# A change to a kernel

A Trainium2 kernel in raw Bass. Each change is traced through the code before it is run; then its result is given, and at the end why.

## The inputs

From the reference program:

~~~python
D_MODEL = 2048
BATCH = 1
SEQ = 256
DEPTH = 1
RET_HEADS = 8
RET_DK = 128
RET_DV = 256
RET_CHUNK = 128
ROPE_BASE = 10000.0
SWA_Q_HEADS = 16
SWA_KV_HEADS = 4
SWA_HEAD_DIM = 64
SWA_WINDOW = 128
SWA_BLOCK = 128
D_FF = 5632
CONV_WIDTH = 3
RMS_EPS = 1e-6
RET_QK_W = RET_HEADS * RET_DK
RET_V_W = RET_HEADS * RET_DV
SWA_Q_W = SWA_Q_HEADS * SWA_HEAD_DIM
SWA_KV_W = SWA_KV_HEADS * SWA_HEAD_DIM
IN_WIDTHS = (RET_QK_W, RET_QK_W, RET_V_W, RET_V_W, SWA_Q_W, SWA_KV_W, SWA_KV_W, D_MODEL, D_MODEL)
IN_WIDTH = sum(IN_WIDTHS)
IN_SPLITS = tuple(int(s) for s in np.cumsum(IN_WIDTHS)[:-1])
kernel_name = "hybrid_retention_swa_sink_convffn"
_drawn_inputs = setup_inputs
def setup_inputs(seed: int = 0) -> dict:
    key = jax.random.key(seed)
    ks = jax.random.split(key, 16)
    f = jnp.float32
    L = DEPTH
    def nrm(k, shape, scale):
        return jax.random.normal(k, shape, f) * scale
    return {
        "x": jax.random.normal(ks[0], (BATCH, SEQ, D_MODEL), f),
        "g_pre_mix": 1.0 + nrm(ks[1], (L, D_MODEL), 0.02),
        "w_in": nrm(ks[2], (L, D_MODEL, IN_WIDTH), D_MODEL ** -0.5),
        "w_ret_o": nrm(ks[3], (L, RET_V_W, D_MODEL), RET_V_W ** -0.5),
        "w_swa_o": nrm(ks[4], (L, SWA_Q_W, D_MODEL), SWA_Q_W ** -0.5),
        "w_out": nrm(ks[5], (L, D_MODEL, D_MODEL), D_MODEL ** -0.5),
        "swa_sinks": nrm(ks[6], (L, SWA_Q_HEADS), 0.5),
        "g_post_mix": 1.0 + nrm(ks[7], (L, D_MODEL), 0.02),
        "g_pre_ffn": 1.0 + nrm(ks[8], (L, D_MODEL), 0.02),
        "w_up": nrm(ks[9], (L, D_MODEL, 2 * D_FF), D_MODEL ** -0.5),
        "conv_w": nrm(ks[10], (L, CONV_WIDTH, 2 * D_FF), CONV_WIDTH ** -0.5),
        "conv_b": nrm(ks[11], (L, 2 * D_FF), 0.01),
        "w_down": nrm(ks[12], (L, D_FF, D_MODEL), D_FF ** -0.5),
        "g_post_ffn": 1.0 + nrm(ks[13], (L, D_MODEL), 0.02),
    }
def setup_inputs(seed=0):
    import zlib
    import numpy as np
    out = dict(_drawn_inputs(seed))
    spreads = {}
    factors = {'swa_sinks': 5.094,
     'g_post_mix': 3.433,
     'g_pre_ffn': 3.452,
     'conv_b': 6.883,
     'g_post_ffn': 4.806}
    for name, (base, spread) in spreads.items():
        noise = np.random.default_rng([zlib.crc32(name.encode()), seed]).standard_normal(out[name].shape)
        drawn = base * np.exp(spread * noise) if base else spread * noise
        out[name] = __import__('jax').numpy.asarray(drawn.astype(out[name].dtype))
    for name, factor in factors.items():
        out[name] = (out[name] * factor).astype(out[name].dtype)
    return out
~~~

## The kernel

This version passes the check below. Parts that the changes do not touch are left out, as marked.

~~~python
from contextlib import ExitStack
import numpy as np
import concourse.bass as bass
from concourse import mybir
ALU = mybir.AluOpType
ACT = mybir.ActivationFunctionType
AX = mybir.AxisListType
F32 = mybir.dt.float32
F32R = mybir.dt.float32r
I32 = mybir.dt.int32
P = 128
D_MODEL = 2048
SEQ = 256
TT = SEQ // P
KT = D_MODEL // P
RET_HEADS, RET_DK, RET_DV = 8, 128, 256
SWA_HEADS, SWA_KV, SWA_DH, WINDOW = 16, 4, 64, 128
D_FF = 5632
EPS = 1e-6
NB = 512
CHUNK = 2048
HALF = CHUNK // 2
RAW_SLOTS = 4
# ... lines 24 to 28 left out
RV_AT = RK_AT + RET_HEADS * RET_DK
SQ_AT = RV_AT + RET_HEADS * RET_DV
RG_AT = SQ_AT + SWA_HEADS * SWA_DH
GR_AT = RG_AT + RET_HEADS * RET_DV
GS_AT = GR_AT + D_MODEL
PROJ_W = GS_AT + D_MODEL
PROJ_BLOCKS = PROJ_W // NB
G_MERGE = PROJ_BLOCKS
G_OUT = G_MERGE + 6
G_UP = G_OUT + 4
UP_GROUPS = D_FF // 256
G_DOWN = G_UP + UP_GROUPS
DOWN_GROUPS = D_FF // (4 * P)
GROUPS = G_DOWN + DOWN_GROUPS
H_MERGE, H_OUT, H_UP, H_DOWN = (8 * g for g in (G_MERGE, G_OUT, G_UP, G_DOWN))
FF_TILES = D_FF // P
FILL_H = 0
FILL_SWA = FILL_H + KT // 2
# ... lines 47 to 54 stand in the diff
    with ExitStack() as ctx:
        base = (nc.sbuf_base + 31) // 32 * 32
        def place(name, shape, dt, at):
            return nc.alloc_sbuf_tensor_at(name, shape, dt, offset=base + at)
        def sem(name):
            return ctx.enter_context(nc.semaphore(name))
        RAW_AT = 0
        HI_AT = RAW_AT + RAW_SLOTS * CHUNK * 4
        LO_AT = HI_AT + HALF_SLOTS * HALF * 4
        XT_AT = LO_AT + HALF_SLOTS * HALF * 4
        NAT0_AT = XT_AT + KT * 2 * SEQ * 4
        NAT1_AT = NAT0_AT + PROJ_W * 4
        X_AT = NAT1_AT + PROJ_W * 4
        SMALL_AT = X_AT + TT * D_MODEL * 4
        raw = place("raw", [P, RAW_SLOTS, CHUNK], F32, RAW_AT)
# ... lines 70 to 72 left out
        nat = place("nat", [P, TT, PROJ_W], F32, NAT0_AT)
        x_in = place("x_in", [P, TT, D_MODEL], F32, X_AT)
# ... lines 75 to 89 left out
        gain_mix = place("gain_mix", [P, D_MODEL], F32, X_AT)
        x2 = place("x2", [P, TT, D_MODEL], F32, X_AT)
        y_t = place("y_t", [P, FF_TILES, SEQ], F32, NAT0_AT)
        y_split = place("y_split", [P, 2, 4, 2, SEQ], F32R, NAT1_AT)
        gain_ffn = place("gain_ffn", [P, D_MODEL], F32, NAT1_AT + 16384)
        up_lo = place("up_lo", [P, 4, SEQ], F32, NAT1_AT + 24576)
# ... lines 96 to 101 stand in the diff
            at, size = small[0], 4 * int(np.prod(shape[1:]))
            small[0] += (size + 31) // 32 * 32
            return place(name, shape, F32, at)
        ident_sb = tile("ident_sb", [P, P])
        g_pre_sb = tile("g_pre_sb", [P, KT])
        g_ffn_sb = tile("g_ffn_sb", [P, KT])
        sinks_sb = tile("sinks_sb", [P, 2 * SWA_HEADS])
        conv_sb = tile("conv_sb", [P, 2 * FF_TILES, 4])
        x_ss = tile("x_ss", [P, TT])
# ... lines 111 to 114 left out
        swa_m = tile("swa_m", [P, 4])
        swa_neg = tile("swa_neg", [P, 4])
        swa_sd = tile("swa_sd", [P, 4])
        swa_sum = tile("swa_sum", [P, 4])
        swa_se = tile("swa_se", [P, 4])
        swa_den = tile("swa_den", [P, 4])
        swa_rden = tile("swa_rden", [P, 4])
        out_ss = tile("out_ss", [P, TT, 4])
        tot_ss = tile("tot_ss", [P, TT])
        out_rms = tile("out_rms", [P, TT])
        x2_ss = tile("x2_ss", [P, TT])
        x2_rms = tile("x2_rms", [P, TT])
        down_ss = tile("down_ss", [P, TT, 4])
# ... lines 128 to 133 stand in the diff
        small_landed = [sem(f"small_landed{i}") for i in range(5)]
        tables_landed = [sem(f"tables_landed{i}") for i in range(3)]
# ... lines 136 to 141 left out
        weights_used = sem("weights_used")
        fill_done = sem("fill_done")
# ... lines 144 to 149 stand in the diff
        pool_order = sem("pool_order")
        qk_rotated = sem("qk_rotated")
# ... lines 152 to 167 left out
        gate_tanh = sem("gate_tanh")
        ret_gated = sem("ret_gated")
# ... lines 170 to 180 stand in the diff
        taps = sem("taps")
        gelu = sem("gelu")
        y_ready = sem("y_ready")
# ... lines 184 to 189 stand in the diff
            return ps[:, fill_bank(f), :].rearrange("p (q t) -> p q t", q=2)
        def mix_view(kt, n, part):
            at = (kt % 8) * 2 * SEQ
            v = mix_t[:, kt // 8, at:at + n * 2 * SEQ].rearrange("p (q l t) -> p q l t", q=n, l=2)
# ... lines 194 to 203 left out
        def _(sp):
            xv = x.rearrange("(t p) n -> p t n", p=P)
            wv = weights.rearrange("(g j) p n -> g j p n", j=RAW_SLOTS)
            for k in range(8):
                cols, part = slice(2 * P * k, 2 * P * (k + 1)), slice(k % 2 * HALF, (k % 2 + 1) * HALF)
                sp.dma_start(x_in[:, :, cols], xv[:, :, cols]).then_inc(x_landed[k], 16)
                sp.dma_start(raw[:, k // 2, part], wv[0, k // 2][:, part]).then_inc(first_landed[k], 16)
            with sp.Fori(1, GROUPS) as g:
                for j in range(RAW_SLOTS):
                    sp.wait_ge(lo_ready, 8 * g + 2 * j - 6)
# ... lines 214 to 230 stand in the diff
                pool.dma_start(dst[:], src).then_inc(tables_landed[k], 16)
            pool.wait_ge(tables_landed[1], 16)
            pool.wait_ge(z_free, 6)
            qk = nat[:, :, RQ_AT:RV_AT].rearrange("p t (w c) -> p w t c", w=2)
            step = [0]
            def rotate(s):
                lo = qk[:, :, :, bass.ds(RET_DK * s, 64)]
                hi = qk[:, :, :, bass.ds(RET_DK * s + 64, 64)]
                for n, (half, table) in enumerate(((lo, 0), (hi, 1), (lo, 1), (hi, 0))):
                    last = pool.tensor_tensor(rot_tmp[:, n], half, rope_sb[:, table], ALU.mult)
                last.then_inc(pool_order, 1)
                pool.wait_ge(pool_order, s + 1)
# ... lines 243 to 245 left out
            def stage(s, kv, with_k):
                last = pool.tensor_copy(swa_qk[:, 0], nat[:, :, bass.ds(SQ_AT + P * s, P)])
                for a in range(2 * with_k):
                    last = pool.tensor_copy(swa_qk[:, 1, :, 64 * a:64 * a + 64],
                                            nat[:, :, bass.ds(SK_AT + SWA_DH * kv, SWA_DH)])
                last.then_inc(swa_staged, 1)
            def heads(i, first):
                for u in range(2):
# ... lines 254 to 258 left out
                    if first:
                        pool.wait_ge(z_free, 11 + u)
# ... lines 261 to 267 left out
            pool.dma_start(nat[:, :, RG_AT:GR_AT], x.rearrange("(t p) n -> p t n", p=P))\
                .then_inc(x_again_landed, 16)
            pool.wait_ge(weights_used, H_OUT)
# ... lines 271 to 276 stand in the diff
                if isinstance(g, int) and g == 0:
                    act.wait_ge(first_landed[k], 16)
                elif k % 2 == 0:
                    act.wait_ge(raw_landed[k // 2], 16 * g)
                if not (isinstance(g, int) and 8 * g + k < HALF_SLOTS):
                    act.wait_ge(weights_used, 8 * g + k - (HALF_SLOTS - 1))
                nc.scalar.activation(w_hi[:, k % HALF_SLOTS, :],
                                     raw[:, k // 2, (k % 2) * HALF:(k % 2 + 1) * HALF],
                                     ACT.Copy).then_inc(hi_ready, 1)
            def high(f, scale=1.0, gain=None):
                act.wait_ge(fill_done, f + 1)
                if gain is None:
                    nc.scalar.activation(fill_target(f, 0), pair(f), ACT.Copy, scale=scale)\
                        .then_inc(fill_hi, 1)
                    return
                kt = 2 * (f % 8) if f < FILL_H2 else 2 * (f - FILL_H2)
                for q in range(2):
                    last = nc.scalar.activation(fill_target(f, 0)[:, q, :], pair(f)[:, q, :], ACT.Copy,
                                                scale=gain[:, kt + q:kt + q + 1])
                last.then_inc(fill_hi, 1)
            def evict(m, bank):
                act.wait_ge(weights_used, 8 * m + 8)
                for t in range(TT):
# ... lines 300 to 318 stand in the diff
                    s = 2 * i + u
                    for k in range(8):
                        split_hi(2 * i + 11 + u, k)
                        if k == 3:
                            evict(2 * i + 10 + u, 2 * u)
                            act.wait_ge(ret_t_done, s + 1)
                            nc.scalar.activation(qk_t[:], ps[:, 4, :].rearrange("p (w t) -> p w t", w=2),
                                                 ACT.Copy).then_inc(ret_t_copied, 1)
                            act.wait_ge(swa_t_done, s + 1)
                            new = SEQ * (2 - u)
                            nc.scalar.activation(swa_qk_t[:].rearrange("p w t -> p (w t)")[:, 0:new],
                                                 ps[:, 5, 0:new], ACT.Copy).then_inc(swa_t_copied, 1)
# ... lines 331 to 352 left out
            for j in range(4):
                for k in range(8):
# ... lines 355 to 358 left out
                    if k == 4:
                        act.wait_ge(z_free, j + 17)
                        nc.scalar.activation(gate_t[:, j % 2], nat[:, :, RG_AT + NB * j:RG_AT + NB * (j + 1)],
                                             ACT.Tanh, scale=0.5).then_inc(gate_tanh, 1)
# ... lines 363 to 365 left out
            for n in range(4):
                for k in range(12):
                    split_hi(G_MERGE + (12 * n + k) // 8, (12 * n + k) % 8)
                    if n == 0:
                        if k == 3:
                            evict(PROJ_BLOCKS - 1, 0)
                            act.wait_ge(weights_used, H_MERGE)
                        if 3 <= k <= 6:
                            high(FILL_RET + 2 * (k - 3))
                            high(FILL_RET + 2 * (k - 3) + 1)
                    elif k in (5, 6):
                        high(FILL_MIX + 2 * (n - 1) + k - 5, scale=0.5)
                    if k == 6:
# ... lines 379 to 415 stand in the diff
            def up_group_out(i, k, bank):
                if k == 3:
# ... lines 418 to 443 stand in the diff
            act.wait_ge(y_ready, 2)
            stage_hi(0, 0)
            for k in range(8):
                split_hi(G_DOWN, k)
                up_group_out(21, k, 4)
            act.wait_ge(y_ready, UP_GROUPS)
# ... lines 450 to 457 left out
            for i in (9, 10):
                for k in range(8):
                    split_hi(G_DOWN + i, k)
# ... lines 461 to 470 stand in the diff
            def link(ins):
                ins.then_inc(order, 1)
                chain[0] = chain[0] + 1
                dve.wait_ge(order, chain[0])
            def split_lo(g, k):
                dve.wait_ge(hi_ready, 8 * g + k + 1)
                nc.vector.tensor_tensor(w_lo[:, k % HALF_SLOTS, :],
                                        raw[:, k // 2, (k % 2) * HALF:(k % 2 + 1) * HALF],
                                        w_hi[:, k % HALF_SLOTS, :].bitcast(F32), ALU.subtract)\
                    .then_inc(lo_ready, 1)
            def low(f, scale=1.0, gain=None):
                dve.wait_ge(fill_hi, f + 1)
                hi = fill_target(f, 0).bitcast(F32)
                if gain is None:
                    nc.vector.scalar_tensor_tensor(out=fill_target(f, 1), in0=pair(f), scalar=scale, in1=hi,
                                                   op0=ALU.mult, op1=ALU.subtract).then_inc(fill_lo, 1)
                    return
                kt = 2 * (f % 8) if f < FILL_H2 else 2 * (f - FILL_H2)
                for q in range(2):
                    last = nc.vector.scalar_tensor_tensor(
                        out=fill_target(f, 1)[:, q, :], in0=pair(f)[:, q, :],
# ... lines 492 to 514 stand in the diff
            with dve.Fori(1, 11) as g:
                for k in range(8):
                    split_lo(g, k)
            dve.wait_ge(tables_landed[0], 16)
            dve.wait_ge(tables_landed[2], 16)
            dve.wait_ge(small_landed[3], 16)
# ... lines 521 to 596 left out
            def merge_ret(n):
                dve.wait_ge(weights_used, H_MERGE + 12 * n + 12)
# ... lines 599 to 601 left out
                nc.vector.tensor_tensor(gr, gr, gs, ALU.add).then_inc(mixed_ready, 1)
            for n in range(4):
                for k in range(12):
# ... lines 605 to 609 left out
                    else:
                        if k == 3:
                            merge_ret(n - 1)
                        if k in (5, 6):
# ... lines 614 to 627 stand in the diff
                    if p_ == 0:
                        if k == 3:
                            merge_ret(3)
                        if k in (5, 6):
# ... lines 632 to 671 stand in the diff
                            last = nc.vector.scalar_tensor_tensor(
                                out=conv_o[:, f, :], in0=up_pad[:, f, tap:tap + SEQ],
                                scalar=conv_sb[:, bass.ds(up_tile(i, f), 1), tap], in1=conv_o[:, f, :],
                                op0=ALU.mult, op1=ALU.add)
                        if tap == 1:
                            link(last)
                    last.then_inc(taps, 1)
                if k == 7:
                    dve.wait_ge(gelu, i + 1)
# ... lines 681 to 696 stand in the diff
                                        y_split[:, par, :, 0, :].bitcast(F32), ALU.subtract)\
                    .then_inc(y_lo, 1)
# ... lines 699 to 709 left out
            for i in (9, 10):
                for k in range(8):
                    split_lo(G_DOWN + i, k)
                    if k == 4 and i == 9:
                        stage_lo(10, 0)
# ... lines 715 to 762 stand in the diff
                fill(FILL_H + b, lambda q, t: x_in[:, t, (2 * b + q) * P:(2 * b + q + 1) * P])
            pe.wait_ge(small_landed[0], 16)
            fill_x(0)
            for k in range(8):
                if k < 7:
                    fill_x(k + 1)
                products(k, k, from_xt(2 * k), 0, k == 0, k == 7, wait=(fill_lo, k + 1))
            def projection(m, k, bank):
                wait = (z_free, m) if k == 0 else None
                products(8 * m + k, k, from_xt(2 * k), bank, k == 0, k == 7, wait=wait)
# ... lines 773 to 854 left out
            for n in range(4):
                for k in range(12):
# ... lines 857 to 861 left out
                    if k == 0:
                        pe.wait_ge(*((z_free, PROJ_BLOCKS) if n == 0 else (swa_merged, n)))
                    if k == 4:
                        pe.wait_ge(*((z_free, PROJ_BLOCKS + 1) if n == 0 else (mixed_ready, n)))
                    h = H_MERGE + 12 * n + k
                    if k < 4:
                        products(h, k, lambda q, part, t: swa_xt[:, 2 * k + q, part, t * P:(t + 1) * P],
                                 2, k == 0, k == 3, wait=(fill_lo, FILL_SWA + k + 1) if n == 0 else None)
                    else:
                        products(h, k, from_xt(2 * (k - 4)), 0, k == 4, k == 11,
                                 wait=(fill_lo, FILL_RET + k - 4 + 1) if n == 0 else None)
            for p_, banks in enumerate(((2, 4), (0, 6))):
                for k in range(16):
                    group, b, e = k // 4, k // 2 % 2, k % 2
                    kt0 = 4 * group + 2 * e
                    if p_ == 0 and k in (2, 3):
                        fill_mix(FILL_MIX + 6 + k - 2)
                    if k == 0:
                        pe.wait_ge(*((swa_merged, 4) if p_ == 0 else (mixed_ready, 4)))
                    if k == 2:
                        pe.wait_ge(fill_lo, FILL_MIX + 6 + 2 * p_)
# ... lines 883 to 889 stand in the diff
                pe.wait_ge(lo_ready, 8 * i + (H_UP + k + 1))
                hi, lo = w_hi[:, k % HALF_SLOTS, :], w_lo[:, k % HALF_SLOTS, :]
                kt0 = k % 4 * 4
                for q in range(4):
                    kt = kt0 + q
                    for f in range(2):
                        o = ps[:, bank + 2 * (k // 4) + f, :]
                        cols = slice(q * 2 * P + f * P, q * 2 * P + (f + 1) * P)
                        mm(o, hi[:, cols], xt[:, kt, :, :].rearrange("p l t -> p (l t)"),
                           start=kt == 0, stop=False, skip_group_check=True)
                        ins = mm(o[:, 0:SEQ], lo[:, cols], xt[:, kt, 0, :],
# ... lines 901 to 908 stand in the diff
                if k in (1, 2):
                    fill_h2(2 * k + 2)
                    fill_h2(2 * k + 3)
# ... lines 912 to 923 stand in the diff
                        pe.wait_ge(y_lo, i + 1)
                    if first and k in (0, 4):
                        pe.wait_ge(up_free, UP_GROUPS + k // 4)
# ... lines 927 to 933 stand in the diff
                    down(2 * ii + 1 + u, 1 - u, False, False)
# ... lines 935 to 949 left out
    before = np.where(k > q, 0.0, MASKED)
    band = np.concatenate([same, before, same], axis=1).astype(np.float32)
    return np.eye(P, dtype=np.float32), decay, rope, band
# ... lines 953 to 956 left out
    order = [14, 0, 1, 2, 3, 4, 5, 6, 7, 12, 13, 8, 9, 10, 11, 15, 16, 17, 18, 19, 20, 21, 22]
# ... lines 958 to 971 left out
    ident, decay, rope, band = _tables()
# ... lines 973 to 992 left out
~~~

## The check

Each version is built for the chip and then run in the instruction-level simulator with its race detector on. The run must end, and the outputs must be finite and agree with the reference within bounds. A version can fail by a data race, a semaphore race, a deadlock, NaN or inf, wrong values, a read of memory that it has not written, or a refusal by the build. The simulator fills memory that was never written with NaN and refuses most reads of bytes that still belong to an earlier tile.

## Change 1, to the kernel above

~~~diff
--- before.py
+++ after.py
@@ -47,8 +47,10 @@
 FILL_RET = FILL_SWA + 4
 FILL_MIX = FILL_RET + KT // 2
 FILL_H2 = FILL_MIX + KT // 2
+VECTOR_PIECES = ((0, 0), (0, 1), (1, 0), (0, 2), (1, 1))
+POOL_PIECES = ((0, 3), (1, 2), (1, 3))
 MASKED = -3.0e38
-RSQRT_MAGIC = float(0x5F3759DF)
+RSQRT_MAGIC = float(0x5F3759DF - (3 << 23) - (1 << 31))
 def fill_bank(f):
     return 4 + f % 4
 def build(nc, weights, x, g_pre, g_ffn, g_post_mix, g_post_ffn, sinks, conv, ident, decay, rope, band, out):
@@ -96,6 +98,7 @@
         up_pad = place("up_pad", [P, 4, SEQ + 2], F32, NAT1_AT + 28672)
         conv_o = place("conv_o", [P, 4, SEQ], F32, NAT1_AT + 32800)
         gelu_o = place("gelu_o", [P, 2, SEQ], F32, NAT1_AT + 36896)
+        x2_rms_b = place("x2_rms_b", [P, 4, SEQ], F32, NAT1_AT + 38944)
         y_out = place("y_out", [P, TT, D_MODEL], F32, NAT1_AT + 24576)
         small = [SMALL_AT]
         def tile(name, shape):
@@ -128,6 +131,7 @@
         rs_v = tile("rs_v", [P, RET_HEADS * TT])
         rs_t = tile("rs_t", [P, RET_HEADS * TT])
         diag = place("diag", [P, TT, P], F32, NAT0_AT + RG_AT * 4 - 2048)
+        ones = place("ones", [P, P], F32, NAT0_AT + RG_AT * 4 - 1024)
         ps = ctx.enter_context(nc.psum_tensor("ps", [P, 8, NB], F32))
         x_landed = [sem(f"x_landed{i}") for i in range(8)]
         first_landed = [sem(f"first_landed{i}") for i in range(8)]
@@ -144,6 +148,7 @@
         fill_hi = sem("fill_hi")
         fill_lo = sem("fill_lo")
         order = sem("order")
+        scratch_clear = sem("scratch_clear")
         x_squared = sem("x_squared")
         x_rms_ready = sem("x_rms_ready")
         z_free = sem("z_free")
@@ -170,11 +175,14 @@
         swa_gate_tanh = sem("swa_gate_tanh")
         swa_merged = sem("swa_merged")
         mixed_ready = sem("mixed_ready")
+        last_half_tile0 = sem("last_half_tile0")
         out_squared = sem("out_squared")
-        out_scaled = sem("out_scaled")
         x2_ready = sem("x2_ready")
         x2_squared = sem("x2_squared")
         diag_ready = sem("diag_ready")
+        rms_spread = sem("rms_spread")
+        rms_copied = sem("rms_copied")
+        up_scaled = sem("up_scaled")
         up_low = sem("up_low")
         up_free = sem("up_free")
         tap0 = sem("tap0")
@@ -184,6 +192,10 @@
         y_hi = sem("y_hi")
         y_lo = sem("y_lo")
         down_squared = sem("down_squared")
+        out_rms_ready = sem("out_rms_ready")
+        piece_scaled = sem("piece_scaled")
+        pool_result = sem("pool_result")
+        pool_stored = sem("pool_stored")
         result = sem("result")
         stored = sem("stored")
         def pair(f):
@@ -214,17 +226,16 @@
                     sp.dma_start(raw[:, j, :], wv[bass.ds(g, 1), j].rearrange("a p n -> p (a n)"))\
                       .then_inc(raw_landed[j], 16)
             ov = out.rearrange("(t p) n -> p t n", p=P)
-            for t in range(TT):
-                for c in range(2):
-                    cols = slice(c * 1024, (c + 1) * 1024)
-                    sp.wait_ge(result, 2 * t + c + 1)
-                    sp.dma_start(ov[:, t, cols], y_out[:, t, cols]).then_inc(stored, 16)
-            sp.wait_ge(stored, 16 * 2 * TT)
+            for n, (t, c) in enumerate(VECTOR_PIECES):
+                cols = slice(c * NB, (c + 1) * NB)
+                sp.wait_ge(result, n + 1)
+                sp.dma_start(ov[:, t, cols], y_out[:, t, cols]).then_inc(stored, 16)
+            sp.wait_ge(stored, 16 * len(VECTOR_PIECES))
+            sp.wait_ge(pool_stored, 16 * len(POOL_PIECES))
         @block.gpsimd
         def _(pool):
-            for k, (dst, src) in enumerate(((ident_sb, ident), (g_pre_sb, g_pre), (g_ffn_sb, g_ffn),
-                                            (sinks_sb, sinks), (conv_sb, conv))):
-                pool.dma_start(dst[:], src).then_inc(small_landed[k], 16)
+            for k, (dst, src) in enumerate(((g_ffn_sb, g_ffn), (sinks_sb, sinks), (conv_sb, conv))):
+                pool.dma_start(dst[:], src).then_inc(small_landed[k + 2], 16)
             pool.wait_ge(fill_done, FILL_H + KT // 2)
             pool.wait_ge(x_rms_ready, 1)
             for k, (dst, src) in enumerate(((decay_sb, decay), (rope_sb, rope), (band_sb, band))):
@@ -271,6 +282,21 @@
             pool.dma_start(gain_mix[:], g_post_mix).then_inc(gain_mix_landed, 16)
             pool.wait_ge(fill_done, FILL_H2 + 8)
             pool.dma_start(gain_ffn[:], g_post_ffn).then_inc(gain_ffn_landed, 16)
+            pool.wait_ge(rms_copied, 1)
+            with pool.Fori(0, UP_GROUPS) as i:
+                pool.wait_ge(up_free, i + 2)
+                pool.wait_ge(taps, i)
+                pool.tensor_tensor(up_pad[:, :, 2:SEQ + 2], up_lo[:], x2_rms_b[:], ALU.mult)\
+                    .then_inc(up_scaled, 1)
+            for n, (t, c) in enumerate(POOL_PIECES):
+                cols = slice(c * NB, (c + 1) * NB)
+                pool.wait_ge(piece_scaled, n + 1)
+                if (t, c) == (1, 3):
+                    pool.tensor_tensor(y_out[:, t, cols], y_out[:, t, cols], gain_ffn[:, cols], ALU.mult)\
+                        .then_inc(pool_order, 1)
+                    pool.wait_ge(pool_order, RET_HEADS + 1)
+                pool.tensor_tensor(y_out[:, t, cols], y_out[:, t, cols], x2[:, t, cols], ALU.add)\
+                    .then_inc(pool_result, 1)
         @block.scalar
         def _(act):
             def split_hi(g, k):
@@ -300,19 +326,23 @@
                     last = nc.scalar.activation(nat[:, t, bass.ds(NB * m, NB)], ps[:, bank + t, :],
                                                 ACT.Copy, scale=x_rms[:, t:t + 1])
                 last.then_inc(z_free, 1)
+            act.dma_start(ident_sb[:], ident).then_inc(small_landed[0], 16)
+            act.dma_start(g_pre_sb[:], g_pre).then_inc(small_landed[1], 16)
+            act.wait_ge(scratch_clear, 1)
+            nc.scalar.activation(swa_m[:], swa_neg[:], ACT.Copy).then_inc(z_free, 1)
             act.wait_ge(small_landed[1], 16)
             for k in range(8):
                 high(FILL_H + k, gain=g_pre_sb)
+                if k == 7:
+                    nc.scalar.activation(nat[:, 1, GS_AT:PROJ_W], x_in[:, 1, :], ACT.Square,
+                                         accum_out=x_ss[:, 1:2]).then_inc(x_squared, 1)
                 split_hi(0, k)
-            nc.scalar.activation(nat[:, 1, GS_AT:PROJ_W], x_in[:, 1, :], ACT.Square,
-                                 accum_out=x_ss[:, 1:2]).then_inc(x_squared, 1)
-            nc.scalar.activation(swa_se[:, 0:1], g_pre_sb[:, 0:1], ACT.Copy).then_inc(z_free, 1)
-            act.wait_ge(x_rms_ready, 1)
             with act.Fori(0, 5) as i:
                 for u in range(2):
                     for k in range(8):
                         split_hi(2 * i + 1 + u, k)
                         if k == 3:
+                            act.wait_ge(x_rms_ready, 1)
                             evict(2 * i + u, 2 * u)
             with act.Fori(0, 4) as i:
                 for u in range(2):
@@ -379,37 +409,40 @@
                         act.wait_ge(z_free, PROJ_BLOCKS + 1)
                         gs = nat[:, :, GS_AT + NB * n:GS_AT + NB * (n + 1)]
                         nc.scalar.activation(gs, gs, ACT.Tanh, scale=0.5).then_inc(swa_gate_tanh, 1)
-            def squares(half, done_at, dst, banks, ss, signal):
-                act.wait_ge(weights_used, done_at)
-                for b, bank in enumerate(banks):
-                    nb = 2 * half + b
-                    for t in range(TT):
-                        nc.scalar.activation(dst(t, nb), ps[:, bank + t, :], ACT.Square,
-                                             accum_out=ss[:, t, nb:nb + 1]).then_inc(signal, 1)
-            def mixed_out(t, nb):
-                return nat[:, t, GS_AT + NB * nb:GS_AT + NB * (nb + 1)]
+            def squares(t, nb, bank):
+                nc.scalar.activation(nat[:, t, GR_AT + NB * nb:GR_AT + NB * (nb + 1)], ps[:, bank + t, :],
+                                     ACT.Square, accum_out=out_ss[:, t, nb:nb + 1]).then_inc(out_squared, 1)
             for p_ in range(2):
                 for k in range(16):
                     split_hi(G_OUT + 2 * p_ + k // 8, k % 8)
                     if p_ == 0 and k in (5, 6):
                         high(FILL_MIX + 6 + k - 5, scale=0.5)
                     if p_ == 1 and k == 3:
-                        act.wait_ge(mixed_ready, 4)
-                        squares(0, H_OUT + 16, mixed_out, (2, 4), out_ss, out_squared)
-            for k in range(4):
+                        act.wait_ge(weights_used, H_OUT + 16)
+                        for nb, bank in ((0, 2), (1, 4)):
+                            for t in range(TT):
+                                squares(t, nb, bank)
+            for k in range(2):
                 split_hi(G_UP, k)
-            squares(1, H_UP, mixed_out, (0, 6), out_ss, out_squared)
+            act.wait_ge(weights_used, H_UP - 2)
             for t in range(TT):
-                act.wait_ge(x2_ready, t + 1)
+                squares(t, 2, 0)
+            split_hi(G_UP, 2)
+            act.wait_ge(last_half_tile0, 1)
+            squares(0, 3, 6)
+            act.wait_ge(weights_used, H_UP)
+            squares(1, 3, 6)
+            split_hi(G_UP, 3)
+            act.wait_ge(small_landed[2], 16)
+            for k in range(8):
+                high(FILL_H2 + k, gain=g_ffn_sb)
+                if k in (5, 7):
+                    split_hi(G_UP, 4 + k // 7)
+            act.wait_ge(x2_ready, 4 * TT)
+            for t in range(TT):
                 nc.scalar.activation(nat[:, t, GS_AT:PROJ_W], x2[:, t, :], ACT.Square,
                                      accum_out=x2_ss[:, t:t + 1]).then_inc(x2_squared, 1)
-            act.wait_ge(small_landed[2], 16)
-            for k in range(6):
-                high(FILL_H2 + k, gain=g_ffn_sb)
-            split_hi(G_UP, 4)
-            for k in range(6, 8):
-                high(FILL_H2 + k, gain=g_ffn_sb)
-            for k in range(5, 8):
+            for k in (6, 7):
                 split_hi(G_UP, k)
             def up_tile(i, f):
                 return 2 * i + f if f < 2 else FF_TILES + 2 * i + f - 2
@@ -418,26 +451,32 @@
                     act.wait_ge(weights_used, H_UP + 8 * i + 8)
                     nc.scalar.activation(up_lo[:], ps[:, bank:bank + 4, SEQ:2 * SEQ], ACT.Copy)\
                         .then_inc(up_low, 1)
-                if k == 4:
-                    act.wait_ge(up_free, i + 2)
+                if k == 6:
+                    act.wait_ge(up_scaled, i + 1)
                     for f in range(4):
                         c = conv_sb[:, bass.ds(up_tile(i, f), 1), :]
                         last = nc.scalar.activation(conv_o[:, f, :], up_pad[:, f, 0:SEQ], ACT.Identity,
                                                     scale=c[:, 0, 0:1], bias=c[:, 0, 3:4])
                     last.then_inc(tap0, 1)
-                if k == 6:
+                if k == 7:
                     act.wait_ge(taps, i + 1)
                     nc.scalar.activation(gelu_o[:], conv_o[:, 2:4, :], ACT.Gelu_apprx_tanh)\
                         .then_inc(gelu, 1)
             act.wait_ge(small_landed[4], 16)
+            for k in range(8):
+                split_hi(G_UP + 1, k)
+                if k == 5:
+                    act.wait_ge(rms_spread, 1)
+                    for n in range(2):
+                        last = nc.scalar.activation(x2_rms_b[:, 2 * n:2 * n + 2, :],
+                                                    ps[:, 6, :].rearrange("p (f t) -> p f t", f=2), ACT.Copy)
+                    last.then_inc(rms_copied, 1)
+                up_group_out(0, k, 0)
             with act.Fori(0, 10) as ii:
                 for u in range(2):
                     for k in range(8):
-                        split_hi(2 * ii + G_UP + 1 + u, k)
-                        up_group_out(2 * ii + u, k, 4 * u)
-            for k in range(8):
-                split_hi(G_UP + 21, k)
-                up_group_out(20, k, 0)
+                        split_hi(2 * ii + G_UP + 2 + u, k)
+                        up_group_out(2 * ii + 1 + u, k, 4 * (1 - u))
             def stage_hi(i, par):
                 nc.scalar.activation(y_split[:, par, :, 0, :], y_t[:, bass.ds(4 * i, 4), :], ACT.Copy)\
                     .then_inc(y_hi, 1)
@@ -461,10 +500,24 @@
                     if k == 4 and i == 9:
                         stage_hi(10, 0)
             for nb in range(4):
-                act.wait_ge(weights_used, H_DOWN + 80 + 2 * nb + 2)
                 for t in range(TT):
-                    nc.scalar.activation(y_out[:, t, nb * NB:(nb + 1) * NB], ps[:, 2 * nb + t, :], ACT.Square,
+                    if nb == 3 and t == 0:
+                        act.wait_ge(last_half_tile0, 2)
+                    else:
+                        act.wait_ge(weights_used, H_DOWN + 80 + 2 * nb + 2)
+                    nc.scalar.activation(raw[:, nb, t * NB:(t + 1) * NB], ps[:, 2 * nb + t, :], ACT.Square,
                                          accum_out=down_ss[:, t, nb:nb + 1]).then_inc(down_squared, 1)
+            act.wait_ge(out_rms_ready, 1)
+            for t, c in POOL_PIECES:
+                cols = slice(c * NB, (c + 1) * NB)
+                source = ps[:, 7, :] if (t, c) == (1, 3) else y_out[:, t, cols]
+                nc.scalar.activation(y_out[:, t, cols], source, ACT.Copy,
+                                     scale=out_rms[:, t:t + 1]).then_inc(piece_scaled, 1)
+            for n, (t, c) in enumerate(POOL_PIECES):
+                cols = slice(c * NB, (c + 1) * NB)
+                act.wait_ge(pool_result, n + 1)
+                act.dma_start(out.rearrange("(t p) n -> p t n", p=P)[:, t, cols], y_out[:, t, cols])\
+                    .then_inc(pool_stored, 16)
         @block.vector
         def _(dve):
             chain = [0]
@@ -492,23 +545,31 @@
                         scalar=gain[:, kt + q:kt + q + 1], in1=hi[:, q, :],
                         op0=ALU.mult, op1=ALU.subtract)
                 last.then_inc(fill_lo, 1)
-            def rsqrt(y, ss, n, width):
+            def rsqrt(y, ss, n, width, signal=None):
                 v, t = rs_v[:, 0:n], rs_t[:, 0:n]
                 link(nc.vector.tensor_scalar(v, ss, 1.0 / width, EPS, ALU.mult, ALU.add))
                 link(nc.vector.tensor_scalar(y.bitcast(I32), v.bitcast(I32), -0.5, RSQRT_MAGIC,
                                              ALU.mult, ALU.add))
-                for _ in range(3):
-                    link(nc.vector.tensor_tensor(t, y, y, ALU.mult))
+                for n_, scale in enumerate((64.0, 16.0, 4.0)):
+                    link(nc.vector.scalar_tensor_tensor(out=t, in0=y, scalar=scale, in1=y,
+                                                        op0=ALU.mult, op1=ALU.mult))
                     link(nc.vector.tensor_tensor(t, t, v, ALU.mult))
-                    link(nc.vector.tensor_scalar(t, t, -0.5, 1.5, ALU.mult, ALU.add))
-                    link(nc.vector.tensor_tensor(y, y, t, ALU.mult))
+                    last = nc.vector.scalar_tensor_tensor(out=y, in0=t, scalar=-3.0, in1=y,
+                                                          op0=ALU.add, op1=ALU.mult)
+                    if n_ < 2 or signal is None:
+                        link(last)
+                    else:
+                        last.then_inc(signal, 1)
+                        dve.wait_ge(signal, 1)
+            nc.vector.memset(swa_neg[:], 0.0).then_inc(scratch_clear, 1)
             dve.wait_ge(small_landed[1], 16)
             for k in range(8):
                 low(FILL_H + k, gain=g_pre_sb)
+                if k == 7:
+                    link(nc.vector.tensor_tensor_reduce(
+                        out=nat[:, 0, GS_AT:PROJ_W], in0=x_in[:, 0, :], in1=x_in[:, 0, :], scale=1.0,
+                        scalar=0.0, op0=ALU.mult, op1=ALU.add, accum_out=x_ss[:, 0:1]))
                 split_lo(0, k)
-            link(nc.vector.tensor_tensor_reduce(
-                out=nat[:, 0, GS_AT:PROJ_W], in0=x_in[:, 0, :], in1=x_in[:, 0, :], scale=1.0,
-                scalar=0.0, op0=ALU.mult, op1=ALU.add, accum_out=x_ss[:, 0:1]))
             dve.wait_ge(x_squared, 1)
             rsqrt(x_rms[:], x_ss[:], TT, D_MODEL)
             nc.vector.tensor_copy(x_ss[:], x_rms[:]).then_inc(x_rms_ready, 1)
@@ -614,14 +675,11 @@
                             low(FILL_MIX + 2 * (n - 1) + k - 5, scale=0.5)
                     if k == 8:
                         merge_swa(n)
-            def scale_out(half, banks):
-                for b, bank in enumerate(banks):
-                    nb = 2 * half + b
-                    for t in range(TT):
-                        dve.wait_ge(out_squared, 4 * half + 2 * b + t + 1)
-                        nc.vector.tensor_tensor(nat[:, t, GS_AT + NB * nb:GS_AT + NB * (nb + 1)],
-                                                ps[:, bank + t, :], gain_mix[:, NB * nb:NB * (nb + 1)],
-                                                ALU.mult).then_inc(out_scaled, 1)
+            def scale_out(t, nb, bank):
+                dve.wait_ge(out_squared, 2 * nb + t + 1)
+                return nc.vector.tensor_tensor(nat[:, t, GS_AT + NB * nb:GS_AT + NB * (nb + 1)],
+                                               ps[:, bank + t, :], gain_mix[:, NB * nb:NB * (nb + 1)],
+                                               ALU.mult)
             for p_ in range(2):
                 for k in range(16):
                     split_lo(G_OUT + 2 * p_ + k // 8, k % 8)
@@ -632,40 +690,54 @@
                             low(FILL_MIX + 6 + k - 5, scale=0.5)
                     elif k == 5:
                         dve.wait_ge(gain_mix_landed, 16)
-                        scale_out(0, (2, 4))
-            for k in range(4):
+                        for nb, bank in ((0, 2), (1, 4)):
+                            for t in range(TT):
+                                scale_out(t, nb, bank)
+            for k in range(2):
                 split_lo(G_UP, k)
-            scale_out(1, (0, 6))
+            for t in range(TT):
+                scale_out(t, 2, 0)
+            split_lo(G_UP, 2)
+            link(scale_out(0, 3, 6))
+            dve.wait_ge(out_squared, 4 * TT)
             link(nc.vector.tensor_reduce(tot_ss[:], out_ss[:], AX.X, ALU.add))
             rsqrt(out_rms[:], tot_ss[:], TT, D_MODEL)
             dve.wait_ge(x_again_landed, 16)
-            dve.wait_ge(out_scaled, 8)
-            for t in range(TT):
-                nc.vector.scalar_tensor_tensor(out=x2[:, t, :], in0=nat[:, t, GS_AT:PROJ_W],
-                                               scalar=out_rms[:, t:t + 1], in1=nat[:, t, RG_AT:GR_AT],
-                                               op0=ALU.mult, op1=ALU.add).then_inc(x2_ready, 1)
+            def residual(c):
+                cols = slice(c * NB, (c + 1) * NB)
+                for t in range(TT):
+                    nc.vector.scalar_tensor_tensor(out=x2[:, t, cols], in0=nat[:, t, GS_AT:PROJ_W][:, cols],
+                                                   scalar=out_rms[:, t:t + 1],
+                                                   in1=nat[:, t, RG_AT:GR_AT][:, cols],
+                                                   op0=ALU.mult, op1=ALU.add).then_inc(x2_ready, 1)
+            residual(0)
+            for c in range(4):
+                if c < 3:
+                    residual(c + 1)
+                if c == 1:
+                    link(scale_out(1, 3, 6))
+                low(FILL_H2 + 2 * c, gain=g_ffn_sb)
+                low(FILL_H2 + 2 * c + 1, gain=g_ffn_sb)
+                if c > 0:
+                    split_lo(G_UP, 2 + c)
+            nc.vector.memset(up_pad[:, :, 0:2], 0.0).then_inc(up_free, 1)
+            nc.vector.memset(ones[:], 1.0)
             dve.wait_ge(x2_squared, 2)
             rsqrt(x2_rms[:], x2_ss[:], TT, D_MODEL)
             for t in range(TT):
                 last = nc.vector.tensor_scalar(diag[:, t, :], ident_sb[:], x2_rms[:, t:t + 1], None, ALU.mult)
             last.then_inc(diag_ready, 1)
-            for k in range(6):
-                low(FILL_H2 + k, gain=g_ffn_sb)
-            split_lo(G_UP, 4)
-            for k in range(6, 8):
-                low(FILL_H2 + k, gain=g_ffn_sb)
-            for k in range(5, 8):
+            for k in (6, 7):
                 split_lo(G_UP, k)
-            nc.vector.memset(up_pad[:, :, 0:2], 0.0).then_inc(up_free, 1)
             def up_tile(i, f):
                 return 2 * i + f if f < 2 else FF_TILES + 2 * i + f - 2
             UP_LINKS = 1
             def up_group_out(i, k, bank):
                 if k == 3:
                     dve.wait_ge(up_low, i + 1)
-                    nc.vector.tensor_tensor(up_pad[:, :, 2:SEQ + 2], ps[:, bank:bank + 4, 0:SEQ], up_lo[:],
+                    nc.vector.tensor_tensor(up_lo[:], ps[:, bank:bank + 4, 0:SEQ], up_lo[:],
                                             ALU.add).then_inc(up_free, 1)
-                if k == 5:
+                if k == 6:
                     dve.wait_ge(tap0, i + 1)
                     for tap in (1, 2):
                         for f in range(4):
@@ -681,16 +753,16 @@
                     nc.vector.tensor_tensor(y_t[:, bass.ds(2 * i, 2), :], conv_o[:, 0:2, :], gelu_o[:],
                                             ALU.mult).then_inc(y_ready, 1)
             start = chain[0]
+            for k in range(8):
+                split_lo(G_UP + 1, k)
+                up_group_out(0, k, 0)
             with dve.Fori(0, 10) as ii:
                 for u in range(2):
-                    chain[0] = 2 * UP_LINKS * ii + (start + UP_LINKS * u)
+                    chain[0] = 2 * UP_LINKS * ii + (start + UP_LINKS * (1 + u))
                     for k in range(8):
-                        split_lo(2 * ii + G_UP + 1 + u, k)
-                        up_group_out(2 * ii + u, k, 4 * u)
-            chain[0] = start + 20 * UP_LINKS
-            for k in range(8):
-                split_lo(G_UP + 21, k)
-                up_group_out(20, k, 0)
+                        split_lo(2 * ii + G_UP + 2 + u, k)
+                        up_group_out(2 * ii + 1 + u, k, 4 * (1 - u))
+            chain[0] = start + 21 * UP_LINKS
             def stage_lo(i, par):
                 dve.wait_ge(y_hi, i + 1)
                 nc.vector.tensor_tensor(y_split[:, par, :, 1, :], y_t[:, bass.ds(4 * i, 4), :],
@@ -715,48 +787,49 @@
             dve.wait_ge(gain_ffn_landed, 16)
             for nb in range(4):
                 for t in range(TT):
+                    if (nb, t) == (3, 1):
+                        break
                     dve.wait_ge(down_squared, 2 * nb + t + 1)
                     last = nc.vector.tensor_tensor(y_out[:, t, nb * NB:(nb + 1) * NB], ps[:, 2 * nb + t, :],
                                                    gain_ffn[:, nb * NB:(nb + 1) * NB], ALU.mult)
             link(last)
+            dve.wait_ge(down_squared, 4 * TT)
             link(nc.vector.tensor_reduce(tot_ss[:], down_ss[:], AX.X, ALU.add))
-            rsqrt(out_rms[:], tot_ss[:], TT, D_MODEL)
-            for t in range(TT):
-                for c in range(2):
-                    cols = slice(c * 1024, (c + 1) * 1024)
-                    nc.vector.scalar_tensor_tensor(out=y_out[:, t, cols], in0=y_out[:, t, cols],
-                                                   scalar=out_rms[:, t:t + 1], in1=x2[:, t, cols],
-                                                   op0=ALU.mult, op1=ALU.add).then_inc(result, 1)
+            rsqrt(out_rms[:], tot_ss[:], TT, D_MODEL, signal=out_rms_ready)
+            for t, c in VECTOR_PIECES:
+                cols = slice(c * NB, (c + 1) * NB)
+                nc.vector.scalar_tensor_tensor(out=y_out[:, t, cols], in0=y_out[:, t, cols],
+                                               scalar=out_rms[:, t:t + 1], in1=x2[:, t, cols],
+                                               op0=ALU.mult, op1=ALU.add).then_inc(result, 1)
         @block.tensor
         def _(pe):
             mm = nc.tensor.matmul
-            def products(h, k, left, bank, first, last, wait=None):
+            def products(h, k, left, bank, first, last, wait=None, early=None):
                 if wait is not None:
                     pe.wait_ge(*wait)
                 pe.wait_ge(lo_ready, h + 1)
                 hi, lo = w_hi[:, k % HALF_SLOTS, :], w_lo[:, k % HALF_SLOTS, :]
-                for q in range(2):
-                    cols = slice(q * NB, (q + 1) * NB)
-                    for t in range(TT):
-                        o = ps[:, bank + t, :]
+                for t in range(TT):
+                    o = ps[:, bank + t, :]
+                    for q in range(2):
+                        cols = slice(q * NB, (q + 1) * NB)
                         mm(o, left(q, 0, t), hi[:, cols], start=first and q == 0, stop=False,
                            skip_group_check=True)
                         mm(o, left(q, 0, t), lo[:, cols], start=False, stop=False, skip_group_check=True)
                         ins = mm(o, left(q, 1, t), hi[:, cols], start=False, stop=last and q == 1,
                                  skip_group_check=True)
+                    if early is not None and t == 0:
+                        ins.then_inc(early, 1)
                 ins.then_inc(weights_used, 1)
             def from_xt(kt0):
                 return lambda q, part, t: xt[:, kt0 + q, part, t * P:(t + 1) * P]
-            def fill(f, source, diagonal=None):
+            def fill(f, source):
                 if f >= 4:
                     pe.wait_ge(fill_lo, f - 3)
                 for q in range(2):
                     for t in range(TT):
                         o = ps[:, fill_bank(f), q * SEQ + t * P:q * SEQ + (t + 1) * P]
-                        if diagonal is None:
-                            ins = nc.tensor.transpose(o, source(q, t), ident_sb[:])
-                        else:
-                            ins = mm(o, source(q, t), diagonal[:, t, :], start=True, stop=True)
+                        ins = nc.tensor.transpose(o, source(q, t), ident_sb[:])
                 ins.then_inc(fill_done, 1)
             def fill_x(b):
                 pe.wait_ge(x_landed[b], 16)
@@ -883,7 +956,8 @@
                     products(H_OUT + 16 * p_ + k, k,
                              lambda q, part, t: mix_view(kt0 + q, 1, part)[:, 0, t * P:(t + 1) * P],
                              banks[b], group == 0 and e == 0, group == 3 and e == 1,
-                             wait=(fill_lo, FILL_MIX + kt0 // 2 + 1) if p_ == 0 else None)
+                             wait=(fill_lo, FILL_MIX + kt0 // 2 + 1) if p_ == 0 else None,
+                             early=last_half_tile0 if p_ == 1 and k == 15 else None)
             def up_half(i, k, bank):
                 if k == 0 and not (isinstance(i, int) and i == 0):
                     pe.wait_ge(up_free, i)
@@ -901,8 +975,8 @@
                                  start=False, stop=kt == KT - 1, skip_group_check=True)
                 ins.then_inc(weights_used, 1)
             def fill_h2(b):
-                fill(FILL_H2 + b, lambda q, t: x2[:, t, (2 * b + q) * P:(2 * b + q + 1) * P], diagonal=diag)
-            pe.wait_ge(diag_ready, 1)
+                pe.wait_ge(x2_ready, 2 * (b // 2) + 2)
+                fill(FILL_H2 + b, lambda q, t: x2[:, t, (2 * b + q) * P:(2 * b + q + 1) * P])
             for b in range(4):
                 fill_h2(b)
             for k in range(8):
@@ -912,12 +986,21 @@
                 if k < 4:
                     pe.wait_ge(fill_lo, FILL_H2 + 2 * k + 2)
                 up_half(0, k, 0)
+            for k in range(8):
+                if k == 2:
+                    pe.wait_ge(diag_ready, 1)
+                    for n in range(2):
+                        for t in range(TT):
+                            at = n * SEQ + t * P
+                            ins = mm(ps[:, 6, at:at + P], ones[:], diag[:, t, :], start=True, stop=True)
+                    ins.then_inc(rms_spread, 1)
+                if k == 4:
+                    pe.wait_ge(rms_copied, 1)
+                up_half(1, k, 4)
             with pe.Fori(0, 10) as ii:
                 for u in range(2):
                     for k in range(8):
-                        up_half(2 * ii + 1 + u, k, 4 * (1 - u))
-            for k in range(8):
-                up_half(UP_GROUPS - 1, k, 4)
+                        up_half(2 * ii + 2 + u, k, 4 * u)
             def down(i, par, first, last):
                 for k in range(8):
                     if k == 0:
@@ -927,7 +1010,8 @@
                     e = k % 2
                     products(8 * i + (H_DOWN + k), k,
                              lambda q, part, t: y_split[:, par, 2 * e + q, part, t * P:(t + 1) * P],
-                             2 * (k // 2), first and e == 0, last and e == 1)
+                             2 * (k // 2), first and e == 0, last and e == 1,
+                             early=last_half_tile0 if last and k == 7 else None)
             down(0, 0, True, False)
             with pe.Fori(0, 4) as ii:
                 for u in range(2):
~~~

### Trace

1. The diff in order.
- Constants: `VECTOR_PIECES`, `POOL_PIECES`, a new `RSQRT_MAGIC`.
- Buffers: `x2_rms_b` at NAT1+38944, `ones` behind `diag`.
- Semaphores: `scratch_clear`, `last_half_tile0`, `rms_spread`, `rms_copied`, `up_scaled`, `out_rms_ready`, `piece_scaled`, `pool_result`, `pool_stored`; `out_scaled` goes.
- SP: five 512-column stores. Pool: three small loads, a scaling loop over 22 groups, three last pieces.
- ACT: ident and g_pre loads, an earlier x square, `squares` per tile, `high(FILL_H2+k)` ahead of the x2 squares, group 0 peeled, final scaling and stores.
- DVE: `rsqrt` rewritten, `scale_out` per tile, `residual` per 512 columns, `low` interleaved, `up_lo` as sum buffer.
- PE: `products` loops t outside q, with `early`; `fill` loses its diagonal; `fill_h2` waits on `x2_ready`; a ones-by-diag product goes into bank 6.

2. Does the new rsqrt give the same number? The magic is 1597463007 − 25165824 − 2147483648 = −575186465. For v = 1.0 the integer is about −1107863073, inside int32. Subtracting 3<<23 divides by 8, and subtracting 1<<31 sets the sign, so y = −y0/8. Round 1: t = 64y² = y0², times v, then (t−3)·y = (3−t)y0/8 = y1/4. Round 2 with 16 gives −y2/2. Round 3 with 4 gives (3−t)y2/2 = y3. Each step is linked or waited, so the value holds.

3. Start-up. `swa_neg` is memset, `scratch_clear` reaches 1, and ACT copies it to `swa_m` and raises `z_free` to 1, as the removed `swa_se` copy did. ACT waits `x_rms_ready` before every evict in its first loop, so `x_rms` is ready. The x squares now follow `high`/`low` of fill 7; that fill was produced after all eight `x_landed`, so x_in is complete. PE waits `small_landed[0]`, and ACT and DVE wait `small_landed[1]`; the queue changed, the counts did not.

4. `early` in the out projection. For p_=1, k=15, the last t=0 product (bank 6) raises `last_half_tile0` to 1, while t=1 products write bank 7. `squares(0, 3, 6)` waits for 1 and reads bank 6 only. The Trainium skill's PSUM page forbids two engines in one bank and quadrant; here the banks differ. For nb=2, the last product is k=13, so the count is H_OUT+16+14 = H_UP−2, which is the wait printed. `squares(1, 3, 6)` waits H_UP. These accesses are ordered.

5. Who reads banks 6 and 7 for nb=3 before they are reused? `scale_out(t, 3, 6)` reads `ps[:, bank + t, :]`: bank 6 for t=0, bank 7 for t=1. DVE's order is: `link(scale_out(0, 3, 6))`, wait `out_squared` 8, reduce, rsqrt, `residual(0)` (x2_ready 2). Then c=0: `residual(1)` (x2_ready 4), `low(28)`, `low(29)`. Then c=1: `residual(2)` (x2_ready 6), and only then `link(scale_out(1, 3, 6))`. So bank 7 still holds live projection data when x2_ready is 4.

6. When do the new fills write? FILL_SWA = 8, FILL_RET = 12, FILL_MIX = 20, FILL_H2 = 28. `fill_bank` is 4 + f % 4:
- b=0, f=28, bank 4, x2_ready 2, fill_lo 25;
- b=1, f=29, bank 5, x2_ready 2, fill_lo 26;
- b=2, f=30, bank 6, x2_ready 4, fill_lo 27;
- b=3, f=31, bank 7, x2_ready 2·(3//2)+2 = 4, fill_lo 28.

Bank 6 is covered: its DVE reader is linked before any residual. Is bank 7 covered? fill_lo 28 is reached when fills 0 to 27 are lowered, that is, with the last FILL_MIX fill. It needs none of the H2 lows.

7. Could another wait hold `fill_h2(3)` behind `scale_out(1, 3, 6)`? The calls are `for b in range(4): fill_h2(b)`, with only the two waits inside each. PE's earlier waits concern the projection, which is finished. Fills 0 and 1 can be done while DVE works on `residual(1)`. Once that residual completes, PE has eight short transposes for b=2 and b=3. DVE meanwhile has `low(28)`, which waits on ACT's `high(28)`, then `low(29)`, `residual(2)`, and the read of bank 7. No semaphore goes from that read to PE: its `link` raises `order`, which only DVE waits on, and it comes before neither x2_ready 3 nor 4. So PE's write of `ps[:, 7, ...]` and DVE's read of `ps[:, 7, :]` are unordered, and in likely timing the transposes land first. ACT's own read `squares(1, 3, 6)` is safe, since DVE waited `out_squared` 8 before x2_ready moved.

8. Consequence beyond ordering: if the write comes first, out columns 1536 to 2047 of tile 1 are replaced by transposed x2 values and flow into `residual(3)`. That would be wrong values as well, but the unordered pair is met first and exists on every schedule.

9. Remaining places. The ones product writes bank 6 at k=2 of group 1; PE had waited fill_lo FILL_H2+8 in group 0, and `rms_copied` stands before k=4 of group 1, which writes banks 6 and 7. `ones` is memset on DVE ahead of the linked rsqrt and `diag_ready`. It spans 512 bytes after `diag`'s 1024, so they do not overlap.

10. Up groups: `up_free` is 1 from the memset, then i+2; Pool waits i+2 and taps i; ACT's tap0 waits `up_scaled` i+1, which also protects `up_lo` before its next write. Groups 0, 1..20 and 21 use banks 0, 4, 0, ... 4 on all three engines; the chain runs start, start+1+2ii+u, start+21. These counts agree.

11. Tail: `last_half_tile0` 2 covers bank 6 at nb=3, and (1,3) is scaled from bank 7 by ACT. Pool's `pool_order` reaches RET_HEADS+1 after its earlier eight. Five `stored` and three `pool_stored` total the eight pieces.

12. The deciding fault is bank 7: `fill_h2(3)` is released at x2_ready 4 while `scale_out(1, 3, 6)` runs only after x2_ready 6. It does not depend on unseen lines. The forecast is a data race reported on PSUM bank 7, ahead of the wrong values it could cause.

Verdict before the run: it fails with a data race (chance of passing: 4 in 100).

### Result

The version failed with a data race.

~~~text
PsumBankConflict: PSUM bank conflict (core 0): DVE READ(ps) and the earlier PE WRITE(ps) both use PSUM bank 7, partitions 0-31, and nothing orders them: the earlier instruction is PE instruction #3520 and engine DVE is only synchronized with PE instructions through #3512.
Prior Instruction I-5345 :  PE Matmult out=[dt.float32@ps_set+3968:[[4096, 128], [1, 128]]] in=[dt.float32@ident_sb_80_set:[[128, 128], [1, 128]], dt.float32@x2_70_set+2944:[[4096, 128], [1, 128]]] start_tensor_calc=True stop_tensor_calc=True is_transpose=True tile_size=(128, 128) tile_position=(0, 0)  update:S[fill_done]++1
Current Instruction I-2350 : DVE TensorTensor wait:S[out_squared]>=8 out=[dt.float32@nat_53_set+23040:[[23552, 128], [1, 512]]] in=[dt.float32@ps_set+3584:[[4096, 128], [1, 512]], dt.float32@gain_mix_69_set+1536:[[2048, 128], [1, 512]]] op=AluOpType.mult  update:S[order]++1
~~~

## Trying a fix

Steps 5 to 7 hold: PE #3520, I-5345, is a transpose into bank 7; DVE's I-2350 is `scale_out(1, 3, 6)`. A repair must complete that read before `x2_ready` reaches 4. Placing it after `residual(0)` does so and still releases `fill_h2(0)` and `fill_h2(1)` early.

~~~diff
--- before.py
+++ after.py
@@ -712,9 +712,8 @@
                                                    op0=ALU.mult, op1=ALU.add).then_inc(x2_ready, 1)
             residual(0)
+            link(scale_out(1, 3, 6))
             for c in range(4):
                 if c < 3:
                     residual(c + 1)
-                if c == 1:
-                    link(scale_out(1, 3, 6))
                 low(FILL_H2 + 2 * c, gain=g_ffn_sb)
                 low(FILL_H2 + 2 * c + 1, gain=g_ffn_sb)
~~~

The link makes DVE wait for the bank 7 read before `residual(1)` raises `x2_ready` to 3 and 4, so `fill_h2(3)` follows it. The read needs only `out_squared` 8, already waited, and `gain_mix` columns 1536 to 2047, which `x2` overwrites only in `residual(3)`. The number of links is unchanged, so no count shifts; and since the read waits only for `out_squared` 8, which DVE has already waited for, no cycle of waits appears. The remaining risk is a later fault in the up groups or the tail that the first one hid. Chance of passing: 82 in 100.

The patched version passed the check.

The check found no race, and the outputs agree with the reference; the patched version was not run on a chip. The patch cures the fault. On DVE it puts the bank 7 read ahead of `residual(1)`, `residual(2)`, `low(28)` and `low(29)`. The count 4 therefore releases `fill_h2(2)` after that read too, although bank 6 did not need it. "must complete that read before `x2_ready` reaches 4" is too strong: a separate semaphore raised by the read and awaited by `fill_h2(3)` would also order it.

## Why change 1 failed

Before the change, `pe.wait_ge(diag_ready, 1)` stood ahead of all the `fill_h2` calls, and DVE raised `diag_ready` after its last read of the projection. The change moved that wait to k=2 of up group 1, behind the fills.

The ordering rule is the message's; the Trainium skill's PSUM page says that a read which collides with a write in one bank and quadrant mostly gets wrong data. A write that lands wholly before the read destroys the projection. In either case the output on a chip could be wrong (not run).

The trace in hindsight. The forecast was right. Steps 5 to 7 decided it, and they hold. The result bears out step 7's timing guess, "the transposes land first": the message calls PE's write the earlier one. Step 11's "earlier eight" rests on left-out `rotate` calls; the patched version keeps that tail and passed the check. The wrong values of step 8 were not seen, since the run stopped at the race.

To carry over. When a coarse wait such as `diag_ready` is replaced by a count per piece, map each newly released PSUM write to its bank and check that every remaining access to that bank by another engine, in the quadrants written, is ordered before the write, by the released count or by another wait.
